# A change to a kernel

A Trainium2 kernel in raw Bass. Each change is traced through the code before it is run; then its result is given, and at the end why.

## The inputs

From the reference program:

~~~python
D_MODEL = 1024
BATCH = 1
SEQ = 512
DEPTH = 1
D_MIX = D_MODEL
D_LRU = D_MIX // 2
LRU_BLOCKS = 8
LRU_BLOCK = D_LRU // LRU_BLOCKS
CONV_WIDTH = 4
LRU_C = 8.0
N_HEADS = 8
N_KV_HEADS = 2
GQA_GROUP = N_HEADS // N_KV_HEADS
HEAD_DIM = (D_MIX - D_LRU) // N_HEADS
D_ATTN = N_HEADS * HEAD_DIM
WINDOW = 128
BLOCK_Q = 128
D_FF = 2816
RMS_EPS = 1e-6
D_IN = 2 * D_LRU + (N_HEADS + 2 * N_KV_HEADS) * HEAD_DIM
MASK_VALUE = -1e30
DEPTH_2 = 2
GRID_W = 64
CTX_LEN = 256
N_MIXERS = 4
D_FF_2 = -(-8 * D_MODEL // (3 * 256)) * 256
DEEPNORM_ALPHA = (2 * DEPTH_2) ** 0.25
DEEPNORM_BETA = (8 * DEPTH_2) ** -0.25
LN_EPS = 1e-5
ROPE_BASE = 10000.0
CHUNK = 64
NEG_INF = -1e30
RET_HEADS = 4
RET_DK = D_MODEL // RET_HEADS
RET_DV = 2 * RET_DK
NA_HEADS = 16
NA_DH = D_MODEL // NA_HEADS
NA_WIN_ROWS = 8
NA_WIN_COLS = 16
NA_QBLOCK_W = 16
NA_BAND_W = NA_QBLOCK_W + NA_WIN_COLS
MLA_HEADS = 16
MLA_NOPE = 64
MLA_ROPE = 32
MLA_V = 64
MLA_Q_LORA = 512
MLA_KV_LORA = 256
MLA_QBLOCK = 128
def setup_inputs(seed=0):
    out = dict(first_inputs(seed))
    for name, value in second_inputs(seed + 1).items():
        if name != "x":
            out[name + "_2"] = value
    return out
def setup_inputs(seed=0):
    import zlib
    import numpy as np
    out = dict(_drawn_inputs(seed))
    spreads = {}
    factors = {'b_rg': 23.322,
     'b_ig': 8.0,
     'ffn2_post_g': 3.373,
     'ada_b_2': 5.858,
     'ln_g_2': 2.856,
     'ln_b_2': 2.764,
     'na_rpb_2': 64.0}
    for name, (base, spread) in spreads.items():
        noise = np.random.default_rng([zlib.crc32(name.encode()), seed]).standard_normal(out[name].shape)
        drawn = base * np.exp(spread * noise) if base else spread * noise
        out[name] = __import__('jax').numpy.asarray(drawn.astype(out[name].dtype))
    for name, factor in factors.items():
        out[name] = (out[name] * factor).astype(out[name].dtype)
    return out
~~~

## The kernel

This version passes the check below. Parts that the changes do not touch are left out, as marked.

~~~python
import itertools
import math
import numpy as np
from collections import deque
from contextlib import ExitStack
import concourse.bass as bass
from concourse import mybir
ALU = mybir.AluOpType
ACT = mybir.ActivationFunctionType
F32 = mybir.dt.float32
F32R = mybir.dt.float32r
P = 128
# ... lines 13 to 22 left out
ALPHA = float((2 * 2) ** 0.25)
RMS_EPS = 1e-6
LN_EPS = 1e-5
NEG = -1e30
SEG1 = ((0, 512),)
SEG2 = ((0, 512), (512, 256))
SUB1 = ((0, 256), (256, 256))
SUB2 = ((512, 256), (0, 256), (256, 256))
SUB3 = ((0, 256), (256, 256), (512, 256))
ACC = 12560
LAST_SQ = 6656
GATE = 4608
COND, ADA_OUT = 6656, 8704
HALVED = (0, 1)
SPARED = (5, 6, 7)
HEAD_ORDER = (0, 4, 1, 5, 2, 6, 3, 7)
BEHIND = [(0, 0, 0, 3), (0, 1, 0, 3), (1, 0, 1, 0), (1, 1, 1, 0), (1, 0, 2, 3)]
QUADS = ("A11", "S1", "S2", "S4", "S3", "A12", "A22")
SMALL = ("A11", "S1", "A12", "S2", "S4", "S3", "A22")
HALF = 20
SUMS = ("T1", "T3", "T2")
PIECES = {384: [("m", 4096)] + [("m", 6656 + 384 * i) for i in (0, 1, 2, 3, 4, 11, 12, 13, 14)] + [
    ("hid", 3072), ("hid", 3456), ("hid", 7168), ("hid", 7552)] + [("m", 6656 + 384 * i) for i in (19, 20, 5, 6, 15, 16, 17, 18, 7, 8, 9, 10)],
    256: [("m", 4096), ("m", 4352)] + [("m", 6656 + 256 * i) for i in range(23)] + [("m", 14608)]}
PARAMS = [
    ("ffn1_pre_g", 8), ("ffn1_post_g", 8), ("mix_pre_g", 8), ("conv_w", 16), ("conv_b", 4),
    ("b_rg", 4), ("b_ig", 4), ("lam", 4), ("g_mix", 8), ("mix_post_g", 8),
    ("ffn2_pre_g", 8), ("ffn2_post_g", 8), ("ada_b", 96), ("ln_g", 32), ("ln_b", 32),
    ("sinks", 8), ("decay", 8),
]
POFF, _n = {}, 0
for _name, _w in PARAMS:
    POFF[_name] = _n
    _n += _w
NPAR = _n
MQ, MK, MV, MS, MP, MO, MX = 0, 2048, 2560, 3072, 5120, 7168, 9216
MBD, MMASK, MGA, MSM = 11280, 12304, 12560, 14608
# ... lines 60 to 66 stand in the diff
BKIND = (0, 1, 1, 2)
BOFF = (16, 8, 0)
ONCE = (0, 2048, 8704)
LATE = 1e12
TABLE = {ACT.Exp: 0, ACT.Sqrt: 1, ACT.Silu: 2, ACT.Sigmoid: 3, ACT.Tanh: 3, ACT.Gelu_apprx_tanh: 4}
VSTART = {0: 0, 128: 1, 256: 2, 384: 3, 64: 4, 192: 5, 320: 6}
class Signal:
    def __init__(self, sem, step):
        self.sem, self.step, self.n, self.when = sem, step, 0, {}
    def of(self, *keys):
        self.n += self.step
        for k in keys:
            self.when[k] = self.n
        return self.sem, self.step
class Board(dict):
    def __init__(self, alloc):
        super().__init__()
        self.alloc, self.real = alloc, False
    def __missing__(self, name):
        self[name] = Signal(self.alloc(name), 16 if name.startswith("d_") else 1)
        return self[name]
    def again(self):
        for s in self.values():
            s.n = 0
        self.real = True
class Lane:
    def __init__(self, engine, board, order):
        self.engine, self.board, self.order, self.passed = engine, board, order, {}
    def play(self, part, items):
        begun = {}
        for it, piece in self.order:
            if not piece:
                begun[it.id] = part[it.kind](it)
            if begun[it.id]:
                next(begun[it.id], None)
    def wait_ge(self, name, key):
        if not self.board.real:
            return
        s = self.board[name]
        v = s.when[key]
        if self.passed.get(name, 0) < v:
            self.passed[name] = v
            self.engine.wait_ge(s.sem, v)
def insort(some, x):
    lo, hi = 0, len(some)
    while lo < hi:
        mid = (lo + hi) // 2
        if some[mid] < x:
            lo = mid + 1
        else:
            hi = mid
    some.insert(lo, x)
# ... lines 119 to 121 left out
    def of(self, *keys):
        for k in keys:
            self.plan.made[self.name, k] = self.plan.ops[self.plan.engine][-1]
        return self, 0
class Op:
    def __init__(self, engine, item, piece, waits, takes, lasts, table, moves):
        self.engine, self.item, self.piece, self.waits = engine, item, piece, waits
# ... lines 129 to 144 left out
        self.ops, self.made, self.waits, self.here, self.engine = {}, {}, [], None, None
# ... lines 146 to 148 left out
    def wait_ge(self, name, key):
        own = self.made.get((name, key))
        self.waits.append(own if own and own.engine == self.engine else (name, key))
    def play(self, part, items):
        for it in items:
# ... lines 154 to 194 left out
        it, piece = self.here
        self.ops[self.engine].append(Op(self.engine, it, piece, self.waits, takes, lasts, table, moves))
        self.waits = []
# ... lines 198 to 202 left out
        it = op.item
# ... lines 204 to 235 left out
        after = {id(a): b for some in self.ops.values() for a, b in zip(some, some[1:])}
# ... lines 237 to 341 left out
def schedule(known=()):
# ... lines 343 to 360 left out
        before = owner.get(b, [])
# ... lines 362 to 375 left out
        wait = next(chains[s][1], None)
# ... lines 377 to 427 left out
    def assign_half(slot, after):
# ... lines 429 to 431 left out
        if srcs[0] == "ret_o":
# ... lines 433 to 440 left out
            put("prep", j=j, slot=slot, after=after, lo=low[j], q=q, pid=pid, small=True)
# ... lines 442 to 450 left out
        put("prep", j=j, slot=slot, after=after, lo=low[j], q=q, pid=pid)
# ... lines 452 to 459 left out
    def assign(slot, after):
# ... lines 461 to 467 left out
        put("prep", j=j, slot=slot, after=after, lo=low[j], q="")
# ... lines 469 to 494 left out
    def columns(specs, segs, batch=1, banks=None, between=None):
        last = None
        for i in range(0, len(specs), batch):
            some = specs[i:i + batch]
            held = [block(sp[0], sp[1]) for sp in some]
            for si, (t0, n) in enumerate(segs):
                for (_, _, nk, src, outs), j in zip(some, held):
                    for base, emptier, post in outs:
# ... lines 503 to 505 left out
                        g = put("mm", w=j, slot=where[j], lo=low[j], base=base, nk=nk, src=src, t0=t0, n=n, bank=b, po=0,
# ... lines 507 to 519 left out
    def one_by_one(specs, segs):
        held = [block(sp[0], sp[1]) for sp in specs]
        for si, (t0, n) in enumerate(segs):
            force_tokens(t0, n)
            groups = []
            for (_, _, nk, src, outs), j in zip(specs, held):
                ready(j)
                b = bank()
                groups.append(put("mm", w=j, slot=where[j], lo=low[j], base=0, nk=nk, src=src, t0=t0, n=n, bank=b, po=0,
# ... lines 529 to 534 left out
    def by_steps(specs, segs, banks=(), seats=None, kept=None):
# ... lines 536 to 538 left out
        for si, (t0, n) in enumerate(segs):
            force_tokens(t0, n)
            groups, posts, two = [], [], []
            for i, ((_, _, nk, src, outs), j) in enumerate(zip(specs[:4], held)):
                (_, emptier, post), = outs
                ready(j)
                if i < 2:
                    two.append(banks[i] if banks and si == 0 else following())
                    g = put("group", w=j, slot=where[j], lo=low[j], t0=t0, n=n, bank=two[i], po=0, before=seat(two[i], emptier, len(items)), ends=[])
                else:
                    g = put("group", w=j, slot=where[j], lo=low[j], t0=t0, n=n, bank=two[i - 2], po=256, before=[], ends=[groups[i - 2].id, len(items)])
# ... lines 550 to 562 left out
            for (_, _, nk, src, outs), j in zip(specs[4:], held[4:]):
# ... lines 564 to 566 left out
                g = put("mm", w=j, slot=where[j], lo=low[j], base=0, nk=nk, src=src, t0=t0, n=n, bank=b, po=0, before=seat(b, emptier, len(items)))
# ... lines 568 to 573 left out
    def one_pass(specs, held, t0, n, last):
        force_tokens(t0, n)
        for (_, _, nk, src, ((base, emptier, post),)), j in zip(specs, held):
            ready(j)
            b = bank()
            g = put("mm", w=j, slot=where[j], lo=low[j], base=base, nk=nk, src=src, t0=t0, n=n, bank=b, po=0,
# ... lines 580 to 588 left out
    def rows_by_group(srcs, ver, after, key, dest, order=(4, 5, 0, 1, 2, 3), pairs=False, banks=(), early=0, low_dest=None, done=None):
# ... lines 590 to 592 left out
        for i in range(0, 6, size):
# ... lines 594 to 599 left out
            for k in range(DC):
                put("rows", groups=groups, k=k, w=ready(held[k // 2]), slot=where[held[k // 2]], lo=low[held[k // 2]], ver=ver, last=last)
# ... lines 602 to 619 left out
    def sum_add(inst, s, c, tile, ready, square, after=(), late=False):
        it = dict(inst=inst, s=s, c=c, tile=tile, ready=ready, square=square, after=list(after), off=0, keys=[])
# ... lines 622 to 652 left out
        off, after, keys = tmp("b", 256)
# ... lines 654 to 720 left out
        off, after, keys = tmp("b", 256)
# ... lines 722 to 732 left out
        before = seat(b, "ln_t", (inst, 7, s))
# ... lines 734 to 771 left out
    def ffn(f, gu, dn, parts, segs, subs, ends, ver, down, scaled, between=None, first=6, whole=1, steps=together, begun=None, per=48, ahead=None, halves=None):
# ... lines 773 to 885 left out
    def seven_products(f, ver, gu, blocks, n, gates, over_hid, pitch, turned):
        for pi, k, c in (blocks,):
# ... lines 888 to 892 left out
            def product(name, q, x, before):
                j = ops[q]
                ready(j)
                g = put("seven", w=j, slot=where[j], lo=low[j], name=name, f=f, ver=ver, x=x, n=n, bank=banks[name],
# ... lines 897 to 922 left out
            product("P5", "S1", "T1", seat(banks["P5"], "drain_dve", (*key, "C12")))
            s5, keys5 = snap("P5")
            product("P6", "S2", "T2", [("snap", (*key, "P1"))])
# ... lines 926 to 932 left out
            product("P7", "S3", "T3", [("snap", (*key, "P6"))])
# ... lines 934 to 942 left out
            product("P4", "A22", "T4", [("drain_dve", (*key, "C22"))])
# ... lines 944 to 957 left out
    def gated(inst, layer, g, last, chain, x_first, x_before=None):
        def post(pi, j, gr):
            who = 0 if gr.t0 < 512 else 1
            ss = range(gr.t0 // 256, (gr.t0 + gr.n) // 256)
            put("gated", inst=inst, layer=layer, who=who, gm=g, j=j, g=gr.id, bank=gr.bank, po=gr.po, t0=gr.t0, n=gr.n,
                x=x_before(j, gr.t0, gr.n) if x_before and pi - 1 in TURNED else
# ... lines 964 to 970 left out
    def first_mixer():
# ... lines 972 to 974 left out
        def projection(w, name, dst, by=None):
# ... lines 976 to 1131 left out
        for i, (j, t0) in enumerate([(j, 0) for j in range(6)] + [(0, 256), (1, 256)]):
            b = 4 + i // 2
            ready(held[j])
            if i % 2 == 0:
                g = put("group", w=held[j], slot=where[held[j]], lo=low[held[j]], j=j, t0=t0, n=256, bank=b, po=0,
                        before=seat(b, "drain_act", len(items)), ends=[])
            else:
                g = put("group", w=held[j], slot=where[held[j]], lo=low[held[j]], j=j, t0=t0, n=256, bank=b, po=256,
# ... lines 1140 to 1170 left out
        for j, t0 in [(6, 0), (7, 0)] + [(j, 256) for j in range(2, 8)]:
            b = bank()
            ready(held[j])
            g = put("mm", w=held[j], slot=where[held[j]], lo=low[held[j]], base=0, nk=DC, src=("y",), t0=t0, n=256, bank=b, po=0,
# ... lines 1175 to 1181 left out
    def retention():
# ... lines 1183 to 1202 left out
        def seven_pair(what, h, i):
# ... lines 1204 to 1208 left out
            def product(name, q, x, before):
                j = ops[q]
                ready(j)
                g = put("seven", w=j, slot=where[j], lo=low[j], name=name, f="ret", ver=4, x=x, n=n, bank=banks[name],
# ... lines 1213 to 1230 left out
            product("P5", "S1", "T1", seat(banks["P5"], "drain_dve", (*key, "C12")))
            s5, keys5 = snap("P5")
            product("P6", "S2", "T2", [("snap", (*key, "P1"))])
# ... lines 1234 to 1239 left out
            product("P7", "S3", "T3", [("snap", (*key, "P6"))])
# ... lines 1241 to 1255 left out
            product("P4", "A22", "T4", [("drain_dve", (*key, "C22"))])
# ... lines 1257 to 1277 left out
        def attend(h):
            lows = []
            for what, t0, i in order:
# ... lines 1281 to 1291 left out
                if h and (t0, i) == (512, 1) and h - 1 not in TURNED:
# ... lines 1293 to 1309 left out
        def latents(h):
            finish(h, 0, 512)
            gated_values(h, 0, 512)
            if h in TURNED:
# ... lines 1314 to 1324 left out
        def gated_values(h, t0, n):
            for c in range(4):
                put("ret_y", h=h, c=c, t0=t0, n=n)
                if h not in TURNED:
# ... lines 1329 to 1337 left out
        def small_products(h, between):
            waiting, last = [], None
            for j2 in range(4):
# ... lines 1341 to 1345 left out
                def product(name, q, x, before, key=key, ops=ops, banks=banks, j2=j2):
                    j = ops[q]
                    ready(j)
                    g = put("seven", w=j, slot=where[j], lo=low[j], name=name, f="out", ver=h, x=x, n=384, bank=banks[name],
# ... lines 1350 to 1353 left out
                def add(name, g, row, col, key=key, banks=banks, j2=j2):
                    j = j2 * 2 + row
                    for t0, n in (((0, 384),), ((384, 128), (512, 256)))[col]:
                        cell = (row, col, t0)
                        before = [("drain_dve", ("l00", h - 1, j, s)) for s in range(t0 // 256, -(-(t0 + n) // 256))]
                        if h - 1 in TURNED:
# ... lines 1360 to 1371 left out
                p5 = product("P5", "S1", "T1", leaves("P5", ("P3", 384), ("P3", 512)))
# ... lines 1373 to 1375 left out
                p6 = product("P6", "S2", "T2", a1)
# ... lines 1377 to 1381 left out
                if j2 == 3:
                    add("P4", product("P4", "A22", "T4", a2), 1, 0)
                p7 = product("P7", "S3", "T3", a6)
# ... lines 1385 to 1389 left out
                def rest(product=product, add=add, a7=a7):
                    nonlocal last
                    last = product("P4", "A22", "T4", a7)
# ... lines 1393 to 1400 left out
        def output(h, between=None):
# ... lines 1402 to 1405 left out
            if h in TURNED:
# ... lines 1407 to 1443 left out
        for h in range(n_head):
# ... lines 1445 to 1457 left out
            if h:
                once = [h] if h == n_head - 1 or h in TURNED else []
# ... lines 1460 to 1468 left out
    def neighbourhood():
# ... lines 1470 to 1485 left out
        for half in range(2):
# ... lines 1487 to 1511 left out
            def keys_of(pair, si):
# ... lines 1513 to 1520 left out
                g = put("mm", w=j, slot=where[j], lo=low[j], base=0, nk=DC, src=("h", 6), t0=t0, n=n, bank=b, po=0,
# ... lines 1522 to 1674 left out
    for it in items:
        if it.kind in ("ada", "load") or it.kind == "prep" and not it.q:
# ... lines 1677 to 1702 left out
class Tiles:
# ... lines 1704 to 1753 left out
    def turned(self, f, name, part, c, n):
# ... lines 1755 to 1757 left out
        if name == "T4":
# ... lines 1759 to 1761 left out
    def full(self, f, name, c, n):
# ... lines 1763 to 1765 left out
        where, o = PIECES[n][24 + c % 2 if name == "T4" else c * 6 + SUMS.index(name) * 2 + 1]
# ... lines 1767 to 1774 left out
    def factor(self, it, part, k):
        if it.f == "out":
            if it.x[0] == "T":
                return self.ret_turned(it.x, part, k)
# ... lines 1779 to 1867 left out
    def ret_turned(self, name, part, k):
        o = RTURN + RET.index(name) * 1536 + (k * 2 + part) * 384
        return self.H[:, o:o + 384]
    def ret_sum(self, name, k):
        o = RTURN + RET.index(name) * 1536 + (k * 2 + 1) * 384
        return self.HP[:, o:o + 384]
# ... lines 1874 to 1922 left out
def sync_program(e, w, S, m, dram, items, loads):
# ... lines 1924 to 1927 left out
    def ring(upto):
        while loaded[0] < min(upto, len(loads)):
            r = loaded[0]
            loaded[0] += 1
            if r >= NR:
# ... lines 1933 to 1935 left out
                elif old.kind == "load":
                    for j, lo in old.last:
                        w.wait_ge("hi", j)
                        w.wait_ge(lo, j)
                else:
                    w.wait_ge("hi", old.j)
                    w.wait_ge(old.lo, old.j)
# ... lines 1943 to 1973 left out
        elif it.kind in ("prep", "ada", "load"):
# ... lines 1975 to 2021 left out
def tensor_program(e, w, S, m, items):
# ... lines 2023 to 2034 left out
        if kind == "h":
            wait_h(it.src[1], k, it.t0, it.n)
            return m.h(0, k, it.t0, it.n), m.h(1, k, it.t0, it.n)
        pitch = 512
        if kind == "hid":
            pitch = it.src[3]
            for s in halves(it.t0, it.n):
                w.wait_ge("hid_lo", (it.src[1], it.src[2], k, s))
        elif kind == "y":
            for s in halves(it.t0, it.n):
                w.wait_ge("y_lo", (k, s))
        elif kind == "yr":
            w.wait_ge("ret_lo", (it.src[1], 0 if it.t0 < 512 else 512, k))
            return m.ret_yr(it.src[1], 0, k, it.t0, it.n), m.ret_yr(it.src[1], 1, k, it.t0, it.n)
        else:
            w.wait_ge("drain_dve", ("na_y", k // 4, k % 4))
        return m.hid(0, k, pitch, it.t0, it.n), m.hid(1, k, pitch, it.t0, it.n)
    def warm(it):
        for i in range(11):
            e.matmul(m.PS[:, 5, 0:P], m.par("ada_b", 0, P), m.par("ada_b", 0, P), start=True, stop=True)
    def mm(it):
        out = m.PS[:, it.bank, 0:it.n]
        for k in range(it.nk):
            if k:
                yield
            xhi, xlo = moving(it, k)
            if k == 0:
                w.wait_ge(it.lo, (it.w, 0) if it.w in HALVED else it.w)
                wait_all(it.before)
            if k == 4 and it.w in HALVED:
                w.wait_ge(it.lo, (it.w, 1))
            o = it.base + k * P
            done = products(out, m.weight(0, it.slot, o, P), m.weight(1, it.slot, o, P), xhi, xlo, k == 0, k == it.nk - 1)
        done.then_inc(*S["ps"].of(it.id))
    def seven(it):
        out, nk = m.PS[:, it.bank, 0:it.n], 2 if it.f == "out" else 4
        for k in range(nk):
            if k:
                yield
            if it.f == "out" and it.x[0] == "T":
                w.wait_ge("ret_tlo", (it.ver, it.x, k))
            elif it.f == "out":
                for seg in ((0,), (0, 512))[int(it.x[2]) - 1]:
                    w.wait_ge("ret_lo", (it.ver, seg, (int(it.x[1]) - 1) * 2 + k))
            elif it.x[0] == "T":
                w.wait_ge("t_lo", (it.f, it.x, k))
            else:
                wait_h(it.ver, (int(it.x[1]) - 1) * 4 + k, (int(it.x[2]) - 1) * it.n, it.n)
            if k == 0:
                w.wait_ge(it.lo, it.w)
                wait_all(it.before)
            done = products(out, m.weight(0, it.slot, k * P, P), m.weight(1, it.slot, k * P, P), m.factor(it, 0, k), m.factor(it, 1, k),
                            it.first and k == 0, k == nk - 1, True)
        done.then_inc(*S["ps"].of(it.id))
    def step(it):
        k = it.k
        xhi, xlo = moving(it, k)
        for g in it.groups:
            if it.first:
                w.wait_ge(g.lo, g.w)
                wait_all(g.before)
            done = products(m.ps(g), m.weight(0, g.slot, k * P, P), m.weight(1, g.slot, k * P, P), xhi, xlo,
                            it.first and not g.po, it.last, True)
            if it.last and g.ends:
                done.then_inc(*S["ps"].of(*g.ends))
    def rows(it):
        k, j = it.k, it.w
        w.wait_ge(it.lo, j)
        o = k % 2 * 512
        for g in it.groups:
            wait_h(it.ver, k, g.tt * P, P)
            if k == 0:
                wait_all(g.before)
            done = products(m.PS[:, g.bank, :], m.h(0, k, g.tt * P, P), m.h(1, k, g.tt * P, P),
                            m.weight(0, it.slot, o, 512), m.weight(1, it.slot, o, 512), k == 0, k == 7)
            if k == 7:
                done.then_inc(*S["ps"].of(g.id))
        if it.last and k % 2 == 1 and k < 7:
            done.then_inc(*S["used"].of(j))
    def mean(it):
        out = m.PS[:, it.bank, 0:256]
        w.wait_ge("acc", (it.inst, it.s, "both"))
        wait_all(it.before)
        e.matmul(out, m.one1024, m.acc(it.s, 7), start=True, stop=True).then_inc(*S["ps"].of(("mean", it.inst, it.s)))
# ... lines 2119 to 2274 left out
                v = NVV + t * 512 + (it.c * 2 + hd) * 64
                done = e.matmul(m.PS[hd * 64:hd * 64 + 64, 4 + hd, it.b * P:(it.b + 1) * P], m.at(v, 64),
                                m.na_t(it.to[hd])[:, kt // 2, kt % 2 * P:(kt % 2 + 1) * P], start=kt == 0, stop=kt == 3,
                                skip_group_check=True)
        done.then_inc(*S["na_ps"].of(("o", it.half, it.p)))
    part = {"warm": warm, "mm": mm, "seven": seven, "rows": rows, "lru_gate": lru_gate, "v_turn": v_turn,
            "att_scores": att_scores, "att_turn": att_turn, "att_out": att_out, "mix_root": mix_root,
            "ret_score": ret_score, "ret_value": ret_value, "ret_finish": ret_finish, "na_scores": na_scores,
            "na_turn": na_turn, "na_attend": na_attend, "step": step, "mean": mean, "root_sum": root_sum, "root_row": root_row,
            "lead_mean": lead_mean, "lead_root": lead_root}
    w.wait_ge("d_par", 0)
    w.play(part, items)
def scalar_program(e, w, S, m, dram, items):
    def wait_all(events):
        for ev in events:
            w.wait_ge(*ev)
    def cond(it):
        w.wait_ge("d_cond", it.turn)
        e.activation(m.M[:, COND:COND + 2048], m.M[:, COND:COND + 2048], ACT.Silu).then_inc(*S["cond"].of(it.turn))
    def setup(it):
        e.activation(m.MOD[:, 232:264], m.par("ln_b", 0, 32), ACT.Identity, scale=ALPHA).then_inc(*S["setup_act"].of("lnb"))
    def prep(it):
        j = it.j
        if j in HALVED:
            for half in range(2):
                some = slice(half * 512, half * 512 + 512)
                if half:
                    yield
                w.wait_ge(f"d_half{j}{half}", 0)
                e.copy(m.WHI[:, it.slot, some], m.RAW[:, j, some]).then_inc(*S["hi"].of((j, half), j))
            return
        if it.q[:1] == "S":
            w.wait_ge("wadd", (it.pid, it.q))
        else:
            w.wait_ge(f"d_ring{it.raw % NR}", it.raw)
        wait_all(it.after)
        n = 256 if it.small else 512 if it.q else math.prod(it.shape)
        e.copy(m.block(0, it.slot, n), m.raw(it)).then_inc(*S["hi"].of(j))
    def y_hi(it):
        for t in RET:
            w.wait_ge("ret_tsum", (it.h, t, it.k))
            e.copy(m.ret_turned(t, 0, it.k), m.ret_sum(t, it.k)).then_inc(*S["ret_thi"].of((it.h, t, it.k)))
            if t != "T4":
                yield
    def snap(it):
        w.wait_ge("ps", it.g)
        wait_all(it.after)
        e.copy(m.tmp(it.off, it.n), m.PS[:, it.bank, 0:it.n]).then_inc(*S["snap"].of(it.key))
    def seven_silu(it):
        s = m.at(GATE + it.slot * 512, it.n)
        w.wait_ge("drain_dve", it.key)
        e.activation(s, s, ACT.Silu).then_inc(*S["silu"].of(it.key))
    def seven_lo(it):
        key, t = it.key[:3], m.tmp(it.off, it.n)
        w.wait_ge("drain_dve", (*key, "up", it.key[3]))
        wait_all(it.over)
        for out, src in m.token_parts(it, 0, t):
            done = e.copy(out, src)
        done.then_inc(*S["hid_hi"].of((*key, "half", it.key[3])))
    def t_hi(it):
        for i, t in enumerate(SUMS):
            if i:
                yield
            w.wait_ge("t_full", (it.f, t, it.c))
            wait_all(it.after)
            e.copy(m.turned(it.f, t, 0, it.c, it.n), m.full(it.f, t, it.c, it.n)).then_inc(*S["t_hi"].of((it.f, t, it.c)))
    def t4_hi(it):
        w.wait_ge("t_full", (it.f, "T4", it.c))
        wait_all(it.after)
        e.copy(m.turned(it.f, "T4", 0, it.c, it.n), m.full(it.f, "T4", it.c, it.n)).then_inc(*S["t_hi"].of((it.f, "T4", it.c)))
    def square(it):
        src = m.f(it.c, it.s * 256, 256) if it.tile == "f" else m.x(it.c, it.s * 256, 256, it.inst)
        key = (it.inst, it.s, it.c)
        wait_all(it.ready)
        wait_all(it.after)
        if it.c < 2:
            e.activation(m.acc(it.s, it.c), src, ACT.Square).then_inc(*S["acc_act"].of(key))
        else:
            e.activation(m.tmp(it.off, 256), src, ACT.Square).then_inc(*S["sq"].of(key))
    def root_sum(it):
        w.wait_ge("ps", ("root", it.inst, it.s))
# ... lines 2356 to 2384 left out
        e.activation(m.tmp(it.off, 256), x, ACT.Identity, scale=scale, bias=bias).then_inc(*S["h_full"].of((4, it.c, it.s)))
# ... lines 2386 to 2398 left out
        e.activation(m.tmp(it.uoff, 256), t, ACT.Identity, scale=scale, bias=bias).then_inc(*S["h_full"].of((it.ver, it.c, it.s)))
# ... lines 2400 to 2459 left out
    def rec_d(it):
        w.wait_ge("lru_dve", ("t2", it.c))
# ... lines 2462 to 2635 left out
def vector_program(e, w, S, m, items):
# ... lines 2637 to 2643 left out
    def prep_lo(it):
# ... lines 2645 to 2653 left out
        elif it.lo == "lo_dve":
# ... lines 2655 to 2673 left out
            w.wait_ge("wadd", (it.pid, "S3"))
            wait_all(it.taken)
            done = e.tensor_tensor(s2, q22, q11, ALU.subtract)
        else:
            w.wait_ge("wadd", (it.pid, "S2"))
            w.wait_ge("hi", it.pid + QUADS.index("S2"))
            w.wait_ge("lo_dve", it.pid + QUADS.index("S2"))
            done = e.tensor_tensor(s2, q12, s2, ALU.subtract)
        done.then_inc(*S["wadd"].of((it.pid, it.q)))
    def small_sum(it):
        r = it.raw
        a11, a12, a21, a22 = (m.piece(r, q, None) for q in ("A11", "A12", "A21", "A22"))
        if it.q == "S3":
            w.wait_ge(f"d_ring{r % NR}", r)
            w.wait_ge("hi", it.pid)
            w.wait_ge("lo_pool", it.pid)
            done = e.tensor_tensor(a11, a11, a21, ALU.subtract)
        elif it.q == "S1":
            w.wait_ge("wadd", (it.pid, "S3"))
            done = e.tensor_tensor(a21, a21, a22, ALU.add)
        elif it.q == "S2":
            w.wait_ge("wadd", (it.pid, "S3"))
            wait_all(it.after)
            done = e.tensor_tensor(m.piece(r, "S2", it.slot), a22, a11, ALU.subtract)
        else:
            w.wait_ge("wadd", (it.pid, "S2"))
            wait_all(it.after)
            done = e.tensor_tensor(m.piece(r, "S4", it.slot), a12, m.piece(r, "S2", it.slots["S2"]), ALU.subtract)
        done.then_inc(*S["wadd"].of((it.pid, it.q)))
    def y_sum(it):
        if it.pool:
            return
        h, k = it.h, it.k
        b11, b21 = m.ret_o(h, k, 0, 384), m.ret_o(h, k + 2, 0, 384)
        b12, b22 = m.ret_o(h, k, 384, 384), m.ret_o(h, k + 2, 384, 384)
        t1, t2, t3, t4 = (m.ret_sum(t, k) for t in RET)
        for c in (k, k + 2):
            for seg in (512, 0):
                w.wait_ge("ret_y", (h, c, seg))
        wait_all(it.after)
        e.tensor_tensor(t1, b12, b11, ALU.subtract).then_inc(*S["ret_tsum"].of((h, "T1", k)))
        e.tensor_tensor(t3, b22, b12, ALU.subtract).then_inc(*S["ret_tsum"].of((h, "T3", k)))
        w.wait_ge("ret_tsum", (h, "T1", k))
        e.tensor_tensor(t2, b22, t1, ALU.subtract).then_inc(*S["ret_tsum"].of((h, "T2", k)))
        w.wait_ge("ret_tsum", (h, "T2", k))
        e.tensor_tensor(t4, b21, t2, ALU.subtract).then_inc(*S["ret_tsum"].of((h, "T4", k)))
    def y_lo(it):
        if it.pool:
            return
        for t in RET:
            w.wait_ge("ret_thi", (it.h, t, it.k))
            w.wait_ge("ret_tsum", (it.h, "T4", it.k))
            lo = m.ret_turned(t, 1, it.k)
            e.tensor_tensor(lo, m.ret_sum(t, it.k), m.ret_turned(t, 0, it.k), ALU.subtract).then_inc(*S["ret_tlo"].of((it.h, t, it.k)))
    def out_add(it):
        x = m.x(it.j, it.t0, it.n)
        w.wait_ge("ps", it.g)
        wait_all(it.x)
        o = it.t0 % 384
        e.scalar_tensor_tensor(out=x, in0=m.PS[:, it.bank, o:o + it.n], scalar=m.mod(0, it.who, 2, it.j), in1=x,
                               op0=ALU.mult, op1=ALU.add).then_inc(*S["out_add"].of(it.key))
    def seven_add(it):
        t = m.tmp(it.off, it.n)
        out = m.at(GATE + it.out * 512, it.n) if it.out is not None else t
        w.wait_ge("ps", it.g)
        w.wait_ge("snap", it.snap)
        wait_all(it.after)
        e.tensor_tensor(out, t, m.PS[:, it.bank, 0:it.n], ALU.add).then_inc(*S["drain_dve"].of(it.key))
    def seven_up(it):
        s, t = m.at(GATE + it.slot * 512, it.n), m.tmp(it.off, it.n)
        if it.source is None:
            w.wait_ge("ps", it.g)
            w.wait_ge("silu", (*it.key[:3], "C11"))
            wait_all(it.after)
            done = e.tensor_tensor(t, s, m.PS[:, it.bank, 0:it.n], ALU.mult)
        else:
            w.wait_ge("drain_dve", (*it.key[:3], "C22"))
            w.wait_ge("silu", (*it.key[:3], "C12"))
            wait_all(it.after)
            done = e.tensor_tensor(t, s, m.tmp(it.source, it.n), ALU.mult)
        done.then_inc(*S["drain_dve"].of((*it.key[:3], "up", it.key[3])))
    def seven_lo(it):
        key, t = it.key[:3], m.tmp(it.off, it.n)
        w.wait_ge("hid_hi", (*key, "half", it.key[3]))
        for (out, src), (hi, _) in zip(m.token_parts(it, 1, t), m.token_parts(it, 0, t)):
            done = e.tensor_tensor(out, src, hi, ALU.subtract)
        done.then_inc(*S["hid_lo"].of((*key, "half", it.key[3]), *it.los))
    def t_full(it):
        n = it.n
        wait_all(it.after)
        for t, c, t0 in (("T1", it.c, 0), ("T3", it.c, n), ("T2", it.c + 4, n)):
            for s in halves(t0, n):
                w.wait_ge("h_lo", (it.ver, c, s))
            e.tensor_tensor(m.full(it.f, t, it.c, n), m.h(0, c, t0, n), m.h(1, c, t0, n), ALU.add).then_inc(*S["t_sum"].of((it.f, t, it.c)))
    def t4_full(it):
        n, full = it.n, m.full(it.f, "T4", it.c, it.n)
        if it.f == "ret":
            wait_all(it.after)
        elif it.c > 1:
            w.wait_ge("t_lo", (it.f, "T4", it.c - 2))
        for s in halves(0, n):
            w.wait_ge("h_lo", (it.ver, it.c + 4, s))
        e.tensor_tensor(full, m.h(0, it.c + 4, 0, n), m.h(1, it.c + 4, 0, n), ALU.add).then_inc(*S["t_sum"].of((it.f, "T4", it.c)))
        for part in range(2):
            w.wait_ge("t_lo", (it.f, "T2", it.c))
            w.wait_ge("t_sum", (it.f, "T4", it.c) if part == 0 else (it.f, "T4 hi", it.c))
            done = e.tensor_tensor(full, full, m.turned(it.f, "T2", part, it.c, n), ALU.subtract)
            done.then_inc(*(S["t_full"].of((it.f, "T4", it.c)) if part else S["t_sum"].of((it.f, "T4 hi", it.c))))
    def t4_lo(it):
        w.wait_ge("t_hi", (it.f, "T4", it.c))
        wait_all(it.after)
        e.tensor_tensor(m.turned(it.f, "T4", 1, it.c, it.n), m.full(it.f, "T4", it.c, it.n), m.turned(it.f, "T4", 0, it.c, it.n), ALU.subtract).then_inc(
            *S["t_lo"].of((it.f, "T4", it.c)))
    def t_add(it):
        f11, f12, f22 = (m.full(it.f, t, it.c, it.n) for t in SUMS)
        w.wait_ge("t_sum", (it.f, "T2", it.c))
        e.tensor_tensor(f11, f12, f11, ALU.subtract).then_inc(*S["t_full"].of((it.f, "T1", it.c)))
        w.wait_ge("t_full", (it.f, "T1", it.c))
        e.tensor_tensor(f12, f22, f12, ALU.subtract).then_inc(*S["t_full"].of((it.f, "T3", it.c)))
        w.wait_ge("t_full", (it.f, "T3", it.c))
        e.tensor_tensor(f22, f22, f11, ALU.subtract).then_inc(*S["t_full"].of((it.f, "T2", it.c)))
    def t_lo(it):
        for i, t in enumerate(SUMS):
# ... lines 2797 to 2799 left out
            if t == "T1":
                w.wait_ge("t_full", (it.f, "T2", it.c))
# ... lines 2802 to 2893 left out
    def rms_send(it):
        hi, lo = m.h(0, it.c, it.s * 256, 256), m.h(1, it.c, it.s * 256, 256)
        w.wait_ge("h_hi", (it.ver, it.c, it.s))
        e.scalar_tensor_tensor(out=lo, in0=m.x(it.c, it.s * 256, 256), scalar=m.par(it.gain, it.c), in1=hi,
# ... lines 2898 to 3072 left out
    def rec_c(it):
        th = m.lru("th", it.c)
        w.wait_ge("lru_act", ("sq", it.c))
        e.scalar_tensor_tensor(out=th, in0=m.xl(it.c, 0, L), scalar=1.0, in1=th, op0=ALU.add, op1=ALU.mult).then_inc(*S["lru_dve"].of(("t1", it.c)))
        yield
        w.wait_ge("lru_dve", ("t1", it.c))
        e.tensor_scalar(th, th, -1.0, 0.0, ALU.mult, ALU.max).then_inc(*S["lru_dve"].of(("t2", it.c)))
# ... lines 3080 to 3225 left out
        w.wait_ge("ret_ps", ("s", it.h, it.t0, it.i))
        if it.t0 == 0 and it.kt >= 4:
            w.wait_ge("ret_dve", ("d3", it.h))
            w.wait_ge("ret_gs", it.h)
        else:
            w.wait_ge("ret_ll", it.h)
        wait_all(it.after)
        dd = m.at(RST + decay_column(it.t0, it.kt), it.n)
        e.scalar_tensor_tensor(out=m.ret_raw(it.h, it.at, it.n), in0=m.PS[:, it.bank, 0:it.n], scalar=0.0625, in1=dd,
                               op0=ALU.mult, op1=ALU.mult).then_inc(*S["drain_dve"].of(("ret_p", it.h, it.t0, it.i)))
    def ret_low(it):
        w.wait_ge("p_hi", (it.h, it.t0, it.i))
        e.tensor_tensor(m.ret_p(it.h, 1, it.at, it.n), m.ret_raw(it.h, it.at, it.n), m.ret_p(it.h, 0, it.at, it.n), ALU.subtract).then_inc(*S["p_lo"].of((it.h, it.t0, it.i)))
    def ret_copy(it):
        w.wait_ge("ret_act", ("sq", it.h, it.t0, 1))
        a = m.tmp(it.offs[0], it.n)
        e.tensor_tensor(a, a, m.tmp(it.offs[1], it.n), ALU.add).then_inc(*S["ret_dve"].of(("sa", it.h, it.t0)))
    def ret_finish(it):
        h, t0, n = it.h, it.t0, it.n
        a = m.tmp(it.offs[0], n)
        w.wait_ge("ret_dve", ("sa", h, t0))
        w.wait_ge("ret_pool", ("sb", h, t0))
        e.tensor_tensor(a, a, m.tmp(it.offs[2], n), ALU.add).then_inc(*S["ret_dve"].of(("s", h, t0)))
    def ret_recip(it):
        h, t0, rs = it.h, it.t0, m.rs(it.t0, it.n)
        w.wait_ge("drain_act", ("ret_rs", h, t0))
        e.reciprocal(rs, rs).then_inc(*S["ret_dve"].of(("rs", h, t0)))
    def ret_y(it):
        h, t0, c = it.h, it.t0, it.c
        o = m.ret_o(h, c, t0, it.n)
        w.wait_ge("ret_dve", ("rs", h, t0))
        e.tensor_tensor(o, o, m.rs(t0, it.n), ALU.mult).then_inc(*S["ret_n"].of((h, t0, c)))
        yield
        w.wait_ge("ret_n", (h, t0, c))
        w.wait_ge(f"d_g{h}", 0)
        e.tensor_tensor(o, o, m.ret_gate(it.h, c, it.t0, it.n), ALU.mult).then_inc(*S["ret_y"].of((h, c, t0)))
    def ret_split(it):
        h, t0, c = it.h, it.t0, it.c
        w.wait_ge("ret_act", ("hi", h, t0, c))
        if h in TURNED:
            w.wait_ge("ret_tsum", (h, "T4", c % 2))
        e.tensor_tensor(m.ret_yr(it.h, 1, c, t0, it.n), m.ret_o(it.h, c, t0, it.n), m.ret_yr(it.h, 0, c, t0, it.n), ALU.subtract).then_inc(
            *S["ret_lo"].of((h, t0, c)))
    def na_q(it):
        w.wait_ge("na_hi", it.g)
        wait_all(it.after)
        e.scalar_tensor_tensor(out=m.na_q(1, it.c, 0, 512), in0=m.PS[:, it.bank, :], scalar=-0.125, in1=m.na_q(0, it.c, 0, 512),
                               op0=ALU.mult, op1=ALU.subtract).then_inc(*S["drain_dve"].of(it.g, ("na_q", it.half, it.c)))
    def na_k(it):
        w.wait_ge("na_hi", it.g)
        wait_all(it.after)
        e.tensor_tensor(m.na_k(1, it.c, it.t0, it.n), m.PS[:, it.bank, 0:it.n], m.na_k(0, it.c, it.t0, it.n), ALU.subtract).then_inc(
            *S["drain_dve"].of(it.g, ("na_k", it.half, it.c, it.t0)))
    def na_scores(it):
        for hd in range(2):
            k, key = it.at[hd], (it.half, it.p, hd)
            if hd:
                yield
            w.wait_ge("na_ps", ("s", *key))
            w.wait_ge("bm", "zero")
            w.wait_ge("bm", (it.half, it.c, BKIND[it.b], hd))
            wait_all(it.after[hd])
            e.tensor_tensor_reduce(m.na_w(k).rearrange("p (a t) -> p a t", a=2), m.PS[:, hd, :].rearrange("p (a t) -> p a t", a=2),
                                   m.na_b(BKIND[it.b], hd), 1.0, 3.0e38, ALU.add, ALU.min, m.na_small(k, 0)).then_inc(
                *S["drain_dve"].of(("na_s", *key)))
    def na_probs(it):
        for hd in range(2):
            s, k, key = m.na_w(it.at[hd]), it.at[hd], (it.half, it.p, hd)
            if hd:
                yield
            w.wait_ge("na_act", ("p", *key))
            e.reciprocal(m.na_small(k, 2), m.na_small(k, 1)).then_inc(*S["na_dve"].of(("rc", *key)))
            w.wait_ge("na_dve", ("rc", *key))
            e.tensor_scalar(s, s, m.na_small(k, 2), None, ALU.mult).then_inc(*S["na_w"].of(key))
    def na_y(it):
        k = it.half * 4 + it.c
        for hd in range(2):
            pp = slice(hd * 64, hd * 64 + 64)
            if hd:
                yield
            w.wait_ge("na_act", ("y", k, hd))
# ... lines 3307 to 3316 left out
            "down_f": down_f, "gated": gated, "mix_lambda": mix_lambda, "mix_pad": mix_pad, "scaled": scaled, "conv": conv, "rec_l": rec_l, "rec_c": rec_c,
            "rec_e": rec_e, "rec_g": rec_g, "att_scores": att_scores, "att_probs": att_probs, "att_out": att_out, "att_sum": att_sum, "lru_sum": lru_sum, "mix_apply": mix_apply, "mix_lo": mix_lo,
            "ret_setup": ret_setup, "small_sum": small_sum, "y_sum": y_sum, "y_lo": y_lo, "out_add": out_add, "ret_decay": ret_decay, "side_decay": side_decay, "rope_late": rope_late, "rope_first": rope_first, "rope_second": rope_second, "rope_lo": rope_lo, "rows_split": rows_split,
            "ret_score": ret_score, "ret_low": ret_low, "ret_y": ret_y, "ret_split": ret_split, "ret_copy": ret_copy,
            "ret_finish": ret_finish, "ret_recip": ret_recip, "na_q": na_q, "na_k": na_k, "na_scores": na_scores, "na_probs": na_probs, "na_y": na_y, "na_o": na_o,
            "wadd": wadd, "seven_add": seven_add, "seven_up": seven_up, "seven_lo": seven_lo, "t_full": t_full, "t_add": t_add, "t_lo": t_lo, "t4_full": t4_full, "t4_lo": t4_lo,
            "lead_both": lead_both, "lead_sub": lead_sub, "lead_add": lead_add, "lead_rest": lead_rest, "lead_var": lead_var, "lead_z": lead_z}
    w.wait_ge("d_par", 0)
    w.play(part, items)
def gpsimd_program(e, w, S, m, items):
    def wait_all(events):
        for ev in events:
            w.wait_ge(*ev)
    def prep_lo(it):
        j = it.j
        if it.lo == "lo_pool":
            n = 256 if it.small else math.prod(it.shape)
            if it.q[:1] == "S":
                w.wait_ge("wadd", (it.pid, "S4" if it.q == "S2" else it.q))
            else:
                w.wait_ge(f"d_ring{it.raw % NR}", it.raw)
            w.wait_ge("hi", j)
            e.tensor_tensor(m.block(1, it.slot, n), m.raw(it), m.block(0, it.slot, n), ALU.subtract).then_inc(*S["lo_pool"].of(j))
    def gate(it):
        if it.scaled:
            s = m.at(GATE + it.slot * 512, it.n)
            w.wait_ge("silu", it.key)
            e.tensor_tensor(s, s, m.rs(it.t0, it.n), ALU.mult).then_inc(
                *S["gate_pool"].of(it.key, *((it.f, "rs", h) for h in halves(it.t0, it.n))))
    def y_sum(it):
        if not it.pool:
            return
        h, k = it.h, it.k
        b11, b21 = m.ret_o(h, k, 0, 384), m.ret_o(h, k + 2, 0, 384)
        b12, b22 = m.ret_o(h, k, 384, 384), m.ret_o(h, k + 2, 384, 384)
        t1, t2, t3, t4 = (m.ret_sum(t, k) for t in RET)
        for c in (k, k + 2):
            for seg in (512, 0):
                w.wait_ge("ret_y", (h, c, seg))
        wait_all(it.after)
        e.tensor_tensor(t1, b12, b11, ALU.subtract).then_inc(*S["ret_tsum"].of((h, "T1", k)))
        e.tensor_tensor(t3, b22, b12, ALU.subtract).then_inc(*S["ret_tsum"].of((h, "T3", k)))
        w.wait_ge("ret_tsum", (h, "T1", k))
        e.tensor_tensor(t2, b22, t1, ALU.subtract).then_inc(*S["ret_tsum"].of((h, "T2", k)))
        w.wait_ge("ret_tsum", (h, "T2", k))
        e.tensor_tensor(t4, b21, t2, ALU.subtract).then_inc(*S["ret_tsum"].of((h, "T4", k)))
    def y_lo(it):
        if not it.pool:
            return
        for t in RET:
            w.wait_ge("ret_thi", (it.h, t, it.k))
            w.wait_ge("ret_tsum", (it.h, "T4", it.k))
            lo = m.ret_turned(t, 1, it.k)
            e.tensor_tensor(lo, m.ret_sum(t, it.k), m.ret_turned(t, 0, it.k), ALU.subtract).then_inc(*S["ret_tlo"].of((it.h, t, it.k)))
    def ret_copy(it):
        w.wait_ge("ret_act", ("sq", it.h, it.t0, 3))
        a = m.tmp(it.offs[2], it.n)
        e.tensor_tensor(a, a, m.tmp(it.offs[3], it.n), ALU.add).then_inc(*S["ret_pool"].of(("sb", it.h, it.t0)))
    def lead_z(it):
        if it.pool:
            x = m.x(it.c, 256, 256, "l11")
            w.wait_ge("lead_copy", 0)
            w.wait_ge("root_dve", ("diag", "l11v", 1))
            w.wait_ge("x_mid", ("l11", it.c, 1))
            e.tensor_tensor(x, x, m.acc(1, 3), ALU.subtract).then_inc(*S["x_pool"].of(("l11z", it.c)))
    def na_setup(it):
        wait_all(it.after)
        e.memset(m.at(NZERO, 256), 0.0).then_inc(*S["bm"].of("zero"))
    def na_bias(it):
        w.wait_ge("d_misc", "mask2")
        for hd in range(2):
            if hd:
                yield
            w.wait_ge(f"d_strip{it.at[hd]}", (it.half, it.c))
            wait_all(it.after[hd])
            e.tensor_tensor(m.at(NBM + (it.y * 2 + hd) * 256, 256), m.at(NMSK + it.y * 256, 256), m.at(NSTRIP[it.at[hd]] + BOFF[it.y] * 8, 256),
                            ALU.subtract).then_inc(*S["bm"].of((it.half, it.c, it.y, hd)))
    part = {"prep_lo": prep_lo, "gate": gate,
            "ret_copy": ret_copy, "y_sum": y_sum, "y_lo": y_lo, "na_setup": na_setup, "na_bias": na_bias, "lead_z": lead_z}
    w.wait_ge("d_par", 0)
    w.play(part, items)
def weight_source(dram, name):
    kind, *at = name
    if kind in ("dn1", "dn2", "dn3", "dn4"):
        j, c0, size = at
        if isinstance(j, tuple):
            return dram[kind][j[0]:j[1] + 1, :, c0 * P:(c0 + size) * P].rearrange("a p n -> p a n")
        return dram[kind][j][:, c0 * P:(c0 + size) * P]
    if kind in ("ret_v", "na_v"):
        return dram[kind][at[0], at[1]]
    if kind == "ret_o":
        j2, h = at
        return dram["ret_o"][j2 * 2:j2 * 2 + 2, :, h * 512:(h + 1) * 512].rearrange("a p n -> p a n")
    return dram[kind][at[0]]
# ... lines 3411 to 3418 left out
        S = Board(lambda name: ctx.enter_context(nc.semaphore(name)))
# ... lines 3420 to 3533 left out
~~~

## The check

Each version is built for the chip and then run in the instruction-level simulator with its race detector on. The run must end, and the outputs must be finite and agree with the reference within bounds. A version can fail by a data race, a semaphore race, a deadlock, NaN or inf, wrong values, a read of memory that it has not written, or a refusal by the build. The simulator fills memory that was never written with NaN and refuses most reads of bytes that still belong to an earlier tile. The race detector takes semaphore waits and drains, with what follows from them, as order. Queue order serves between TensorE's matmuls and transposes, except in the row-tile case below; on another engine it does not order a compute instruction's write after an earlier compute instruction's read, whatever the distance. It also counts as data races, when nothing orders them, two engines on one PSUM bank and 32-partition quadrant, reads included; two matmuls from different row tiles of one tiling mode into one bank and quadrant; and two Pool instructions in which different Q7 cores both read or both write the same 16 partitions, the cores being counted from each operand's start partition. A wait on an engine's compute instruction covers its earlier compute instructions. Most reads of SBUF or PSUM bytes last written under another tensor's name are refused, padding included.

## Change 1, to the kernel above

~~~diff
--- before.py
+++ after.py
@@ -60,7 +60,7 @@
 RSET, RGATE, RTURN, RPA, RST = 6144, 3072, 6144, 12288, 13312
 RSIDE, RCS = 12288, 13824
 RET = ("T1", "T2", "T3", "T4")
-TURNED = (1,)
+TURNED = (1, 2)
 NTT, NVV, NSA, NBM, NZERO, NMSK, NSM = 4096, 5120, 9728, 10752, 12288, 13696, 14900
 NSTRIP = (12544, 12928, 13312, 14464)
 BAND0 = (0, 64, 192, 256)
~~~

### Trace

1. The diff has one hunk: `TURNED = (1,)` becomes `(1, 2)`. Retention head 2 takes the seven-product output path. This touches the turned buffers (`ret_turned` in `H`, `ret_sum` in `HP`, from `RTURN = 6144`), the semaphores `ret_tsum`, `ret_thi`, `ret_tlo`, `ret_lo`, `out_add` and `wadd`, the small weight pieces, the PSUM banks of `small_products`, and the branches on `h - 1` and `pi - 1`. With four heads, the cases are: h=0 plain; h=1 turned after plain; h=2 turned after turned (new); h=3 plain after turned.

2. Extent of the turned buffers. The offset is `RTURN + RET.index(name) * 1536 + (k * 2 + part) * 384` and contains no h. T1, k=0, part 0 starts at 6144. T4, k=1, part 1 starts at 6144 + 4608 + 1152 = 11904 and ends at 12288, which equals `RPA`. No space is added, and heads 1 and 2 share the same words.

3. Overwrite of head 1's turned factors. Readers for head 1 are the `seven` matmuls with `f="out"`, `ver=1`, through `m.factor` and `ret_turned(it.x, part, k)`, for j2 = 0 to 3. The last reader is `p7 = product("P7", "S3", "T3", a6)` at j2 = 3. For head 2, `y_sum` writes `ret_sum(t, k)`, the same offsets as part 1. Its waits before its first write are `ret_y (2, c, seg)` and `wait_all(it.after)`. Does `ret_y` cover TensorE's reads? It follows `ret_recip`, which follows `drain_act ("ret_rs", 2, t0)`, which presumably follows a head 2 matmul. That covers head 1's products only if they stand earlier in the TensorE queue. The `between` argument and the deferred `rest` closure show that products are interleaved with other work, and the lines that fill `after` are left out. `y_hi` has only `ret_tsum` waits, so its part 0 writes inherit whatever order `y_sum` has. The question stays open.

4. Other occupants of words 6144 to 12288. `RSET = 6144` equals `RTURN`. If `RSET` is the base of a second per-head set in the `H` storage, chosen by `h % 2`, odd heads own that set. Head 1 would then overwrite its own dead set with the turned sums. Head 2 would overwrite the set that head 3 fills with its projections and reads in `attend(3)`. The `Tiles` lines that use `RSET` are left out, so the aliasing is not established. The printed facts are the equal constants and an offset without a parity term. Any head 3 access to that range would need to be ordered after head 2's, for example by waits on `ret_tsum`, `ret_tlo` or head 2's `ps` keys, and none of the printed consumers (`ret_score`, `ret_low`, `ret_y`) names one outside `it.after`.

5. Updates of x by consecutive turned heads. In `add`, `before = [("drain_dve", ("l00", h - 1, j, s)) ...]` is followed by `if h - 1 in TURNED:`. With `TURNED = (1,)` that branch never runs, because `small_products` runs for h=1 only and h-1=0. It exists to replace keys that a turned predecessor never signals. For h=2 it now runs, and its body is left out. `out_add` reads and writes `m.x(it.j, it.t0, it.n)` on VectorE with cells (0,384), (384,128), (512,256), and both heads use the same cells. The Trainium skill page "VectorE: DVE Perf Modes" states that the pipeline drain does not make a same-engine read after write safe, so each cell needs its `out_add` key. A wait for a key that nothing signals would stop the build. The branch shows that consecutive turned heads were provided for in this place.

6. `ret_split` for h=2 overwrites through `ret_yr(2, 1, ...)` after `ret_tsum (2, "T4", c % 2)`. T4 follows T2 and T1 by waits, and a wait on T4 covers the earlier T3 on that engine. c=0,2 map to k=0 and c=1,3 to k=1, matching the reads of `ret_o(h, k)` and `ret_o(h, k + 2)`. This hazard is closed.

7. `y_lo` waits `ret_thi (2, t, k)` and `ret_tsum (2, "T4", k)` before writing part 1 in place. `seven` waits `ret_tlo (2, x, k)`. All keys carry h, so the counts stay distinct.

8. Head 3's plain output uses `x_before ... if pi - 1 in TURNED`, the branch h=2 used before. `once = [h] if h == n_head - 1 or h in TURNED` now includes 2. `attend` skips its `(512, 1)` item when `h - 1` is turned, now also for h=3. The bodies are left out.

9. Numerics. The sums T1 to T4 and S1 to S4 are split into hi and lo parts exactly as for head 1. One more head adds rounding of the same small order.

10. Weighing. Steps 6, 7 and 9 close, and step 5 shows provision for the case. No printed line makes a fault certain. The riskiest new accesses are head 2's `y_sum` and `y_hi` writes into the head-independent range 6144 to 12288, which begins at `RSET`. No printed wait orders them against head 1's matmul reads or against head 3's use of that range. An unordered overlap there would be reported as a race before any wrong values reach the output. The forecast is a data race, with a pass and wrong values as the next possibilities.

Verdict before the run: it fails with a data race (chance of passing: 36 in 100).

### Result

The version failed with a semaphore race.

~~~text
SemaphoreRace: DVE (I-28836) waits for semaphore $227 ret_tsum >= 1, which can be met by DVE (I-28833) (incremented it to 1) and also by Pool (I-33693) (incremented it to 3), Pool (I-33694) (incremented it to 4): on hardware the wait may pass after either.
~~~

## Trying a fix

`DVE (I-28836)` waits for `ret_tsum >= 1`, counting the increment of `DVE (I-28833)`. `Pool (I-33693)` and `Pool (I-33694)`, which bring it to 3 and 4, are ordered neither after that wait nor after that increment. Both `y_sum` bodies signal `ret_tsum` and both `y_lo` bodies signal `ret_tlo`, split by `it.pool`, while one `Signal.n` numbers the keys engine by engine. `TURNED = (1, 2)` adds a second head: all of one engine's keys for both heads are numbered before the other's, an order the run need not follow; the changed schedule likely also lost the old order between engines. Each semaphore needs one incrementing engine. Moving both bodies to VectorE supplies it, keeps key names for left-out waits and adds no semaphore.

~~~diff
--- before.py
+++ after.py
@@ -2702,6 +2702,4 @@
         done.then_inc(*S["wadd"].of((it.pid, it.q)))
     def y_sum(it):
-        if it.pool:
-            return
         h, k = it.h, it.k
         b11, b21 = m.ret_o(h, k, 0, 384), m.ret_o(h, k + 2, 0, 384)
@@ -2719,6 +2717,4 @@
         e.tensor_tensor(t4, b21, t2, ALU.subtract).then_inc(*S["ret_tsum"].of((h, "T4", k)))
     def y_lo(it):
-        if it.pool:
-            return
         for t in RET:
             w.wait_ge("ret_thi", (it.h, t, it.k))
@@ -3344,29 +3340,4 @@
             e.tensor_tensor(s, s, m.rs(it.t0, it.n), ALU.mult).then_inc(
                 *S["gate_pool"].of(it.key, *((it.f, "rs", h) for h in halves(it.t0, it.n))))
-    def y_sum(it):
-        if not it.pool:
-            return
-        h, k = it.h, it.k
-        b11, b21 = m.ret_o(h, k, 0, 384), m.ret_o(h, k + 2, 0, 384)
-        b12, b22 = m.ret_o(h, k, 384, 384), m.ret_o(h, k + 2, 384, 384)
-        t1, t2, t3, t4 = (m.ret_sum(t, k) for t in RET)
-        for c in (k, k + 2):
-            for seg in (512, 0):
-                w.wait_ge("ret_y", (h, c, seg))
-        wait_all(it.after)
-        e.tensor_tensor(t1, b12, b11, ALU.subtract).then_inc(*S["ret_tsum"].of((h, "T1", k)))
-        e.tensor_tensor(t3, b22, b12, ALU.subtract).then_inc(*S["ret_tsum"].of((h, "T3", k)))
-        w.wait_ge("ret_tsum", (h, "T1", k))
-        e.tensor_tensor(t2, b22, t1, ALU.subtract).then_inc(*S["ret_tsum"].of((h, "T2", k)))
-        w.wait_ge("ret_tsum", (h, "T2", k))
-        e.tensor_tensor(t4, b21, t2, ALU.subtract).then_inc(*S["ret_tsum"].of((h, "T4", k)))
-    def y_lo(it):
-        if not it.pool:
-            return
-        for t in RET:
-            w.wait_ge("ret_thi", (it.h, t, it.k))
-            w.wait_ge("ret_tsum", (it.h, "T4", it.k))
-            lo = m.ret_turned(t, 1, it.k)
-            e.tensor_tensor(lo, m.ret_sum(t, it.k), m.ret_turned(t, 0, it.k), ALU.subtract).then_inc(*S["ret_tlo"].of((it.h, t, it.k)))
     def ret_copy(it):
         w.wait_ge("ret_act", ("sq", it.h, it.t0, 3))
@@ -3393,5 +3364,5 @@
                             ALU.subtract).then_inc(*S["bm"].of((it.half, it.c, it.y, hd)))
     part = {"prep_lo": prep_lo, "gate": gate,
-            "ret_copy": ret_copy, "y_sum": y_sum, "y_lo": y_lo, "na_setup": na_setup, "na_bias": na_bias, "lead_z": lead_z}
+            "ret_copy": ret_copy, "na_setup": na_setup, "na_bias": na_bias, "lead_z": lead_z}
     w.wait_ge("d_par", 0)
     w.play(part, items)
~~~

With one engine signalling `ret_tsum` and one signalling `ret_tlo`, the recorded counts follow program order, so every wait for a sum is met only by its own increment or later ones. The operands and arithmetic stay the same. The new risk is the planned order, now with more work on VectorE. The greater one is what the first message may have hidden: head 2 reusing the range from `RTURN`, or the left-out branch for `h - 1 in TURNED`. Those keep the chance near even. Chance of passing: 50 in 100.

The patched version passed the check.

The pass confirms that the two-engine signalling was the fault; no chip ran the patched version. It leaves `ret_tsum` and `ret_tlo` each with one incrementing engine and keeps head 2 turned, but gives up the overlap of VectorE and Pool on these sums. The message names only `ret_tsum`; `ret_tlo` was not tested alone. "Each semaphore needs one incrementing engine" is too strong: an increment ordered after the wait is safe. That each head used both engines, and the lost order, were guesses at left-out lines.

## Why change 1 failed

By the check's rule, an uncounted increment is safe when ordered after the wait, or after the increments that it counts. Before the change, Pool's `ret_y` waits likely held its sums behind VectorE's; the lines that set `pool` and the order are left out.

A chip could be harmed (not run). The Trainium skill page "VectorE: DVE Perf Modes" says that one intervening instruction, here `t3`, removes a stale same-engine read, so the reported wait alone may be harmless. But the count can reach 4 before `t2` lands, so the T2 wait for 3 can pass early and `t4` can read stale `t2`.

The trace in hindsight. Step 7 went wrong in what it drew from "All keys carry h, so the counts stay distinct." The recorded counts are distinct, but the step took a distinct count to name a distinct producer. No step asked which engines increment `ret_tsum`. The two printed pairs of bodies were enough to raise the question and to rank a semaphore race.

Step 6, "This hazard is closed", is false for the same reason: "a wait on T4 covers the earlier T3" holds only if T4's own increment meets the wait. Step 3 makes the same mistake where it lets the part 0 writes of `y_hi` "inherit whatever order `y_sum` has": a `ret_tsum` wait that another engine's increments can meet passes on no such order. Step 8 says that `attend` skips its `(512, 1)` item, but the printed condition shows only that some left-out lines are guarded. Step 10 carries both errors on: its "Steps 6, 7 and 9 close" holds for step 9 alone.

The sums in step 2 are right. The overlap at `RTURN` suspected in steps 3, 4 and 10 found no support: the patched version changes no offset and no `after`, and it passed the race detector. It does move Pool's share of these writes to VectorE, so that pass does not clear the old placement, and it settles nothing about the chip.

To carry over. When a change sends more items through a path that exists in two engine programs, list the engines that increment each semaphore on that path. Where two engines share one counter, check for each wait that every increment it does not count is ordered after the wait or after the increments that it counts.
